# A change to a kernel

A Trainium2 kernel in Tile. Each change is traced through the code before it is run; then its result is given, and at the end why.

## The inputs

From the reference program:

~~~python
D_MODEL = 2048
BATCH = 1
SEQ = 256
DEPTH = 1
RET_HEADS = 4
RET_HEAD_DIM = 256
RET_WIDTH = RET_HEADS * RET_HEAD_DIM
RET_CHUNK = 128
RET_ROPE_THETA = 10000.0
MOBA_HEADS = 8
MOBA_HEAD_DIM = 128
MOBA_WIDTH = MOBA_HEADS * MOBA_HEAD_DIM
MOBA_BLOCK = 256
MOBA_TOPK = 3
MOBA_Q_CHUNK = 64
ROPE_THETA = 500000.0
ROT_DIM = MOBA_HEAD_DIM // 4
D_FF = 5632
CONV_WIDTH = 3
EPS = 1e-6
IN_SIZES = (RET_WIDTH, RET_WIDTH, RET_WIDTH, RET_WIDTH,
            MOBA_WIDTH, MOBA_WIDTH, MOBA_WIDTH,
            D_MODEL, D_MODEL)
IN_TOTAL = sum(IN_SIZES)
kernel_name = "hybrid_retention_moba_convffn"
_drawn_inputs = setup_inputs
def setup_inputs(seed: int = 0) -> dict:
    key = jax.random.key(seed)
    ks = jax.random.split(key, 14)
    f32 = jnp.float32
    def normal(k, shape, scale):
        return jax.random.normal(k, shape, f32) * scale
    def gain(k, shape):
        return 1.0 + 0.05 * jax.random.normal(k, shape, f32)
    return {
        "x": jax.random.normal(ks[0], (BATCH, SEQ, D_MODEL), f32),
        "attn_norm_w": gain(ks[1], (DEPTH, D_MODEL)),
        "w_in": normal(ks[2], (DEPTH, D_MODEL, IN_TOTAL), D_MODEL ** -0.5),
        "ret_norm_w": gain(ks[3], (DEPTH, RET_WIDTH)),
        "w_ret_up": normal(ks[4], (DEPTH, RET_WIDTH, D_MODEL), RET_WIDTH ** -0.5),
        "w_moba_up": normal(ks[5], (DEPTH, MOBA_WIDTH, D_MODEL), MOBA_WIDTH ** -0.5),
        "w_out": normal(ks[6], (DEPTH, D_MODEL, D_MODEL), D_MODEL ** -0.5),
        "ffn_norm_w": gain(ks[7], (DEPTH, D_MODEL)),
        "w_ffn_up": normal(ks[8], (DEPTH, D_MODEL, 2 * D_FF), D_MODEL ** -0.5),
        "conv_w": normal(ks[9], (DEPTH, CONV_WIDTH, 2 * D_FF), CONV_WIDTH ** -0.5),
        "conv_b": normal(ks[10], (DEPTH, 2 * D_FF), 0.01),
        "w_ffn_down": normal(ks[11], (DEPTH, D_FF, D_MODEL), D_FF ** -0.5),
        "final_norm_w": gain(ks[12], (D_MODEL,)),
    }
def setup_inputs(seed=0):
    import zlib
    import numpy as np
    out = dict(_drawn_inputs(seed))
    spreads = {}
    factors = {'ret_norm_w': 3.491, 'conv_b': 8.0}
    for name, (base, spread) in spreads.items():
        noise = np.random.default_rng([zlib.crc32(name.encode()), seed]).standard_normal(out[name].shape)
        drawn = base * np.exp(spread * noise) if base else spread * noise
        out[name] = __import__('jax').numpy.asarray(drawn.astype(out[name].dtype))
    for name, factor in factors.items():
        out[name] = (out[name] * factor).astype(out[name].dtype)
    return out
~~~

## The kernel

This version passes the check below. Parts that the changes do not touch are left out, as marked.

~~~python
import functools
from contextlib import ExitStack
import numpy as np
import concourse.bass as bass
import concourse.tile as tile
from concourse import mybir
from concourse._compat import with_exitstack
F32 = mybir.dt.float32
F32R = mybir.dt.float32r
AF = mybir.ActivationFunctionType
OP = mybir.AluOpType
AX = mybir.AxisListType
PSUM = bass.MemoryType.PSUM
P = 128
S = 256
NT = S // P
D = 2048
KD = D // P
RH, RD = 4, 256
MH, MD = 8, 128
DFF = 5632
NFB = DFF // P
CW = 512
# ... lines 24 to 26 left out
NVEC = V_CONV + 4 * 2 * NFB
RAW_BUFS, PART_BUFS = 4, 4
def pieces_in():
    rw, mw = RH * RD, MH * MD
    rq, rk, rv, rg = 0, rw, 2 * rw, 3 * rw
    mq = 4 * rw
    mk, mv = mq + mw, mq + 2 * mw
    gr = mq + 3 * mw
    gm = gr + D
    out = []
    for hg in range(2):
        for hp in range(2):
            h = 4 * hg + 2 * hp
            out.append(("mqk", h, [(b + MD * x, MD) for x in (h, h + 1) for b in (mk, mq)]))
            if hp == 0:
                out.append(("mv", hg, [(mv + CW * hg, CW)]))
    for hg in range(2):
        vg = [("rv", hg, [(rv + CW * hg, CW)]), ("rg", hg, [(rg + CW * hg, CW)])]
        qk = [("rqk", h, [(rk + RD * h, RD), (rq + RD * h, RD)]) for h in (2 * hg, 2 * hg + 1)]
        out += qk + vg if hg else vg + qk
    gates = [(("gr", c, [(gr + CW * c, CW)]), ("gm", c, [(gm + CW * c, CW)])) for c in range(D // CW)]
    return out, gates
def plan():
    first, gates = pieces_in()
    groups = [(k, n, "w_in", cols, D) for k, n, cols in first]
    for c in range(D // CW):
        for k, n, cols in gates[c]:
            groups.append((k, n, "w_in", cols, D))
        groups.append(("um", c, "w_moba_up", [(CW * c, CW)], MH * MD))
        groups.append(("ur", c, "w_ret_up", [(CW * c, CW)], RH * RD))
    for c in range(D // CW):
        groups.append(("wo", c, "w_out", [(CW * c, CW)], D))
    for f in range(0, NFB, 2):
        cols = [(b + P * x, P) for x in (f, f + 1) for b in (0, DFF)]
        groups.append(("up", f, "w_ffn_up", cols, D))
    for c in range(D // CW):
        groups.append(("dn", c, "w_ffn_down", [(CW * c, CW)], DFF))
    return groups
SEVEN = ((4, 5, 7, 8, 10, 11, 13, 14, 16, 17), (2, 3, 5, 6, 8, 9, 11, 12, 14, 15))
SEVEN_K = ((0, 1, 2, 3, 4, 5, 6, 7, 8, 9), (4, 5, 6, 7, 2, 3, 8, 9, 0, 1))
IN_PLACE = (4, 7, 10, 13, 16)
SUMS_IN_UP = (6, 10, 12, 16, 20, 24, 28, 32, 36, 38)
SUMS_FROM = {1: (2, "xb2"), 4: (4, "xb1"), 5: (3, "ua"), 6: (5, "xb1"), 7: (6, "q1"), 8: (7, "q1"), 10: (8, "wb"),
# ... lines 70 to 76 stand in the diff
    for i in range(n):
        k = where.index(i) if i in where else rest.pop(0)
        out.append((i in where, [(g, k) for g in first]))
    return out
def middle():
    out = []
    for c in range(D // CW):
        out += paired([("gr", c), ("gm", c)], SEVEN_GATES[c], KD // 2)
        for g in (("um", c), ("ur", c)):
            out += [(False, [(g, k), (g, k + 1)]) for k in (0, 2)]
    for p in range(2):
        out += paired([("wo", 2 * p), ("wo", 2 * p + 1)], SEVEN_OUT[p], KD // 2)
    return out
def down():
    out = []
    for p, where in enumerate(SEVEN):
        c = 2 * p
        rest = list(range(len(where), NFB // 4 * 2))
        for i in range(NFB // 2):
            if p == 1 and i == NFB // 2 - 4:
                for d in (c, c + 1):
                    out += [(False, [(rest[j], d), (rest[j + 1], d)]) for j in (0, 2)]
                break
            k = SEVEN_K[p][where.index(i)] if i in where else rest.pop(0)
            out.append((i in where, [(k, c), (k, c + 1)]))
    return out
@with_exitstack
def block(ctx: ExitStack, tc: tile.TileContext, a):
# ... lines 105 to 107 left out
    rp = ctx.enter_context(tc.tile_pool(name="rp", bufs=1, side="right"))
    wp = ctx.enter_context(tc.tile_pool(name="wp", bufs=1))
    wq = ctx.enter_context(tc.tile_pool(name="wq", bufs=1))
    ps = ctx.enter_context(tc.tile_pool(name="ps", bufs=1, space=PSUM))
    banks = ExitStack()
    spare = {"att": banks.enter_context(tc.tile_pool(name="psa", bufs=1, space=PSUM))}
# ... lines 114 to 122 stand in the diff
    wts = a["wts"]
    n_halves = wts.shape[0]
    at_half, order = {}, []
    for kind, n, _, _, rows in groups:
        at_half[kind, n] = sum(r for *_, r in groups[:len(at_half)]) // 256
    for kind, n, _, _, rows in groups:
        if kind == "gr" and n == 0:
            order += [at_half[g] + k for _, two in middle() for g, k in two]
        if kind == "up" or len(order) < at_half["gr", 0]:
# ... lines 132 to 158 stand in the diff
    def load(n, *some):
        if n < n_halves:
            if n not in raws:
                raws[n] = rp.tile([P, 2 * CW], F32, name="raw", bufs=RAW_BUFS)
            if n - 1 in ready:
                nc.sync.dma_start(raws[n][:, :CW], wts[order[n], :, :CW])
                nc.sync.dma_start(raws[n][:, CW:], differences[ready[n - 1], :, 3 * CW:])
# ... lines 166 to 171 stand in the diff
                parts[n] = [wp.tile([P, 2 * CW], F32R, name=x, bufs=PART_BUFS) for x in ("whi", "wlo")]
            for w in some or spans(n):
                split2(parts[n][0][:, w], parts[n][1][:, w], raws[n][:, w])
            if not some or some[0] == spans(n)[-1]:
                raws.pop(n)
                load(n + RAW_BUFS)
    def split2(hi, lo, full, scale=None):
        if scale is None:
            nc.scalar.activation(hi, full, AF.Copy)
            nc.vector.tensor_sub(lo, full, f32(hi))
        else:
            nc.scalar.activation(hi, full, AF.Copy, scale=scale)
            nc.vector.scalar_tensor_tensor(lo, full, scale, f32(hi), op0=OP.mult, op1=OP.subtract)
    stream, between = [], []
    def mm(out, a, b, to=between, **kw):
        to.append(lambda: nc.tensor.matmul(out, a, b, **kw))
# ... lines 188 to 199 left out
    def flip(out, full):
        between.append(lambda: nc.tensor.transpose(out, full, ident))
    def issue():
        middle = len(stream) // 2
        for one_mm in stream[:middle] + between + stream[middle:]:
# ... lines 205 to 211 left out
    def second_pair():
        if "up" not in spare:
            banks.close()
            spare.pop("att")
            spare["up"] = banks.enter_context(tc.tile_pool(name="psu", bufs=1, space=PSUM))
        return spare["up"].tile([P, 2, 512], F32, name="acc2", bufs=2)
    def pair(ap):
        return ap.rearrange("p (a t) -> p a t", a=2)
    def twice(ap):
        return ap[:, None, :].to_broadcast([ap.shape[0], 2, ap.shape[1]])
# ... lines 222 to 228 left out
    def across(r):
        t = att("across")
        for j in range(NT):
# ... lines 232 to 234 left out
    def spawn(task, *args, after=0):
        def stages():
            for _ in range(after):
                yield
            rest = task(*args)
            if rest is not None:
                yield from rest
        tasks.append(stages())
    def run_tasks():
        for g in list(tasks):
            try:
                next(g)
            except StopIteration:
                tasks.remove(g)
# ... lines 249 to 253 left out
    mhalf = sb.tile([P, NT], F32, name="mhalf")
    nc.gpsimd.memset(mhalf, -0.5)
    xtiles = []
    for i, n in enumerate((4, 4, 2, 6)):
        x = px.tile([P, n, 2, S], F32R, name=f"xb{i}", bufs=1)
        xtiles += [x[:, j:j + 2] for j in range(0, n, 2)]
    xb = [xtiles[k // 2][:, k % 2] for k in range(KD)]
    xh, xl = [[x[:, i, :] for x in xb] for i in range(2)]
    ot = {k: px.tile([P, 8, S], F32R, name="ot" + k) for k in ("rh", "rl", "mh", "ml")}
    orows = a["out"].rearrange("(t p) d -> p t d", p=P)
    xrows = a["x"].rearrange("(t p) d -> p t d", p=P)
    p0 = pool(right, "p0", "right")
    p1 = pool(left, "p1")
    k1 = {}
    big = {}
    xts, big["xt"] = {}, {}
    def load_x(k, n=4):
        if k % 8 == 0:
            x = big["xt"][k // 8] = wq.tile([P, 2, D // 2], F32, name="xt", tag=f"q{k // 8}", bufs=1)
# ... lines 273 to 275 left out
    def part_x(k):
        for j in range(k, min(k + 2, KD)):
            split2(xh[j], xl[j], xts[j // 4][:, j % 4, :], vec[:, V_ATTN + j:V_ATTN + j + 1])
            if k == 0:
                part(0, spans(0)[j])
    def setup():
        cst = {}
        def fetch(*names):
            for name in names:
                p = a[name].shape[0]
                cst[name] = p0.tile([p, a[name].shape[1]], F32, name=name)
                nc.sync.dma_start(cst[name], a[name])
        for _ in range(3):
            yield
        sums = p0.tile([P, NT, 2], F32, name="sums")
# ... lines 291 to 315 left out
        nc.vector.reduce_sum(ss, sums, axis=AX.X)
# ... lines 317 to 330 left out
    def keep_v(fulls, vh, vl):
        for t, full in enumerate(fulls):
            split2(vh[:, t], vl[:, t], full.rearrange("p (h d) -> p h d", h=vh.shape[2]), k1["r1"][:, t:t + 1])
    swap16 = [(i + 16) % 32 for i in range(32)]
    def summed(acc, name):
        full = p1.tile([P, 2, S], F32, name=name, tag="full", bufs=2)
# ... lines 337 to 339 left out
    def moba(full, h):
        sw = p1.tile([32, 2, S], F32, name="sw", tag="tmp", bufs=2)
        nc.vector.stream_shuffle(sw, full[:32], swap16)
        nc.vector.tensor_mul(full, full, twice(k1["mcos"]))
        nc.vector.tensor_mul(sw, sw, twice(k1["msin"]))
        nc.vector.tensor_add(full[:32], full[:32], sw)
        yield
        both = p1.tile([P, 2, 2, S], F32R, name="mkq", tag="kq", bufs=4)
        kh, kl = both[:, 0], both[:, 1]
        split2(kh, kl, full)
        yield
# ... lines 351 to 353 left out
        yield
        st = p1.tile([P, 3, 2], F32, name="st", bufs=2)
        pe = p1.tile([P, 384], F32, name="pe", bufs=2)
        rows = (slice(0, P), slice(P, 384))
        own = s[:, :512].rearrange("p (t k) -> p t k", k=S)[:, :, :P]
        nc.vector.tensor_add(own, own, twice(k1["mask"]))
        for t, w in enumerate(rows):
            nc.vector.tensor_reduce(st[:, 0, t:t + 1], s[:, w], axis=AX.X, op=OP.max, negate=True)
        nc.vector.tensor_scalar_mul(st[:, 1, :], st[:, 0, :], MD ** -0.5)
        yield
        for t, w in enumerate(rows):
            nc.scalar.activation(pe[:, w], s[:, w], AF.Exp, scale=MD ** -0.5, bias=st[:, 1, t:t + 1],
                                 accum_out=st[:, 2, t:t + 1])
        ri = p1.tile([P, 2], F32, name="ri", bufs=2)
        nc.vector.reciprocal(ri, st[:, 2, :])
        for t, w in enumerate(rows):
            nc.vector.tensor_scalar_mul(pe[:, w], pe[:, w], ri[:, t:t + 1])
        yield
# ... lines 372 to 375 left out
        yield
        th = p1.tile([P, 384], F32R, name="th", bufs=2)
        tl = p1.tile([P, 384], F32R, name="tl", bufs=2)
        split2(th, tl, pt[:, :384])
        yield
        o = att("o")
        vh, vl = now["mv", h // 4]
        v = [[x[:, t, h % 4, :] for x in (vh, vl)] for t in range(NT)]
        mm3(o[:, :S], *v[0], th[:, :S], tl[:, :S], True, False)
        mm3(o[:, P:S], *v[1], th[:, S:], tl[:, S:], False, True)
        yield
        split2(ot["mh"][:, h, :], ot["ml"][:, h, :], o[:, :S])
    def retention(fulls, h):
        hv = slice((h % 2) * RD, (h % 2 + 1) * RD)
        hs, ls = [], []
        for full in fulls:
            b = p1.tile([P, 2, S], F32, name="rb", tag="tmp", bufs=2)
            for i in range(2):
                nc.vector.tensor_mul(b[:, i, :], full[:, 1 - i, :], k1["rsin"][:, i, :])
            nc.vector.tensor_mul(full, full, twice(k1["rcos"]))
            nc.vector.tensor_add(full, full, b)
        yield
        for full in fulls:
            both = p1.tile([P, 2, 2, S], F32R, name="rkq", tag="kq", bufs=4)
            hs.append(both[:, 0])
            ls.append(both[:, 1])
            split2(hs[-1], ls[-1], full)
        yield
# ... lines 404 to 409 left out
        yield
        full = p1.tile([P, 384], F32, name="sd", tag="pe", bufs=2)
        nc.vector.tensor_mul(full[:, :S], s[:, :S], k1["decay"][:, h, :])
        rest = p1.tile([P, 2, P], F32, name="rest", bufs=1)
        nc.vector.tensor_mul(rest, pair(s[:, S:]), twice(k1["decay"][:, h, :P]))
        nc.vector.tensor_add(full[:, S:], rest[:, 0, :], rest[:, 1, :])
        yield
        th = p1.tile([P, 384], F32R, name="rth", tag="th", bufs=2)
        tl = p1.tile([P, 384], F32R, name="rtl", tag="tl", bufs=2)
        split2(th, tl, full)
        for _ in range(5 if h == 2 else 1):
            yield
        vh, vl = now["rv", h // 2]
        o = att("ro")
        v = [[x[:, t, h % 2, :] for x in (vh, vl)] for t in range(NT)]
        mm3(o[:, :RD], th[:, :P], tl[:, :P], *v[0], True, True)
        mm3(o[:, RD:], th[:, P:S], tl[:, P:S], *v[0], True, False)
        mm3(o[:, RD:], th[:, S:], tl[:, S:], *v[1], False, True)
        yield
        ss = p1.tile([P, NT], F32, name="rss", bufs=2)
        on = p1.tile([P, NT, RD], F32, name="on", **({"tag": "full", "bufs": 2} if h == 3 else {"bufs": 1}))
        for t in range(NT):
            nc.scalar.activation(on[:, t, :], o[:, t * RD:(t + 1) * RD], AF.Square, accum_out=ss[:, t:t + 1])
        r = rsqrt("rr", ss, RD)
        for _ in range(1 + h // 2):
            yield
        gate = now["rg", h // 2]
        for t in range(NT):
            nc.vector.scalar_tensor_tensor(on[:, t, :], o[:, t * RD:(t + 1) * RD], r[:, t:t + 1], gate[:, t, hv],
                                           op0=OP.mult, op1=OP.mult)
        yield
        tr = att("tr")
        for i in range(2):
            for t in range(NT):
                w = slice(i * P, (i + 1) * P)
                flip(tr[:, i * S + t * P:i * S + (t + 1) * P], on[:, t, w])
        yield
        ks = [(2 * h + i, tr[:, i * S:(i + 1) * S], vec[:, V_RET + 2 * h + i:V_RET + 2 * h + i + 1]) for i in range(2)]
        for k, full, w in ks:
            nc.scalar.activation(ot["rh"][:, k, :], full, AF.Copy, scale=w)
# ... lines 450 to 455 stand in the diff
                w = slice((2 * b + i) * P, (2 * b + i + 1) * P)
                for t in range(NT):
                    flip(two[b][:, i * S + t * P:i * S + (t + 1) * P], full[:, t, w])
        yield
        for b in range(2):
            k = 4 * c + 2 * b
# ... lines 462 to 467 stand in the diff
                    split2(xh[k + i], xl[k + i], two[b][:, i * S:(i + 1) * S],
                           vec[:, V_FFN + k + i:V_FFN + k + i + 1])
    def x2_half(pool_x, tag):
        return pool_x.tile([P, NT, 2 * CW], F32, name="x2", tag=tag, bufs=1)
    def x2_of(c, n=1):
        return big["x2"][c // 2][:, :, c % 2 * CW:(c % 2 + n) * CW]
    def squares(c):
        x2 = x2_of(c)
        for t in range(NT):
            nc.scalar.activation(big["junk"], x2[:, t, :], AF.Square, accum_out=big["ss2"][:, t, c:c + 1])
    def second_norm():
        ss = sb.tile([P, NT], F32, name="ss2t")
        nc.vector.reduce_sum(ss, big["ss2"], axis=AX.X)
        r = rsqrt("r2", ss, D)
        yield
        b = across(r)
        yield
        big["r2b"] = sb.tile([P, S], F32, name="r2b")
        nc.vector.tensor_copy(big["r2b"], b)
    def ffn_slot(f):
        if f < 8:
            return ot["rh"][:, f, :], ot["rl"][:, f, :]
        if f < 16:
            return ot["mh"][:, f - 8, :], ot["ml"][:, f - 8, :]
        return big["gh"][:, f - 16, :], big["gl"][:, f - 16, :]
    def ffn(acc, f):
# ... lines 494 to 497 left out
        nc.vector.tensor_mul(u[:, :, 2:], y, twice(big["r2b"]))
        yield
        cv = [vec[:, V_CONV + 4 * (f + j * NFB):V_CONV + 4 * (f + j * NFB) + 4] for j in range(2)]
# ... lines 501 to 506 left out
        yield
# ... lines 508 to 510 left out
        yield
        split2(*ffn_slot(f), g)
    def finish(acc, t, more):
# ... lines 514 to 520 left out
        if more is None:
# ... lines 522 to 524 left out
        for i, v in enumerate(pieces):
            nc.vector.tensor_add(v, more[i], v)
            sq = flat(big["got"][1])[:, (2 * t + i) * half:(2 * t + i + 1) * half]
# ... lines 528 to 547 left out
    def opened(kind, n):
        if kind in ("mv", "rv"):
            if kind == "mv":
                now[kind, n] = [ot["m" + x][:, 4 * n:4 * n + 4, :].rearrange("p h (t d) -> p t h d", t=NT) for x in "hl"]
            else:
                now[kind, n] = [ot["r" + x][:, 4 * n:4 * n + 4, :].rearrange("p (h t) d -> p t h d", t=NT) for x in "hl"]
        elif kind == "rg":
            now[kind, n] = p1.tile([P, NT, CW], F32, name="gate", bufs=1)
        if kind == "rv" and n == 1:
# ... lines 557 to 573 stand in the diff
            if kind == "mv":
                both = p1.tile([P, NT, CW], F32, name="vfull", tag="gate", bufs=1)
                fulls = [both[:, t, :] for t in range(NT)]
            else:
                fulls = [p1.tile([P, CW], F32, name="vfull", tag="full", bufs=2) for _ in range(NT)]
            for t, full in enumerate(fulls):
                nc.scalar.activation(full, acc[:, t, :], AF.Copy)
            spawn(keep_v, fulls, *now[kind, n], after=0 if kind == "rv" else 1 if n else 3)
        elif kind == "rg":
            for t in range(NT):
                nc.scalar.activation(now[kind, n][:, t, :], acc[:, t, :], AF.Silu, scale=k1["r1"][:, t:t + 1])
        elif kind == "mqk":
            for x, t in enumerate((acc, more)):
                spawn(moba, summed(t, "mfull"), n + x, after=5 + x if n == 0 else 2 * x)
        elif kind == "rqk":
            spawn(retention, [summed(t, "rfull") for t in (acc, more)], n)
        elif kind == "up":
# ... lines 591 to 596 stand in the diff
                big["wb"] = pf.tile([P, 2, CW], F32, name="room", tag="wb", bufs=1)
                ua, ub = (pf.tile([P, n * S + 4], F32, name=x, bufs=1) for x, n in (("ua", 4), ("ub", 6)))
                y1, u1 = ua[:, :2 * S], ua[:, 2 * S:]
                u0, y0 = ub[:, :2 * S + 4], ub[:, 2 * S + 4:4 * S + 4]
# ... lines 601 to 607 left out
    idle = p1.tile([P, 2, S], F32, name="idle", tag="tmp", bufs=2)
    nc.vector.memset(idle[:, 0, :], 0.0)
    t = att("idle")
    for _ in range(5):
# ... lines 612 to 627 left out
    def wide_products(accs, k0, halves, nk, blocks):
        tiles = [(k0 + 2 * h + j, hl, b, slice(j * CW + b * P, j * CW + (b + 1) * P))
                 for h, hl in enumerate(halves) for j in range(2) for b in blocks]
        for kt, (hi, _), b, w in tiles:
            mm(accs[b], hi[:, w], xb[kt], start=kt == 0, stop=False, to=stream)
        for kt, (_, lo), b, w in tiles:
            mm(accs[b][:, :S], lo[:, w], xh[kt], start=False, stop=kt == nk - 1, to=stream)
    def seven_parts(n, tt, th, tl):
        r, q = raws.pop(n), raws.pop(n + 1)
        b11, b21, b12, b22 = r[:, :CW], r[:, CW:], q[:, :CW], q[:, CW:]
        for i in range(2):
            parts[n + i] = [wp.tile([P, 2 * CW], F32R, name=x, bufs=PART_BUFS) for x in ("whi", "wlo")]
        nc.vector.tensor_sub(tt[0], b22, b21)
        nc.vector.tensor_sub(b22, b22, b12)
        nc.vector.tensor_sub(tt[1], b12, tt[0])
# ... lines 643 to 655 stand in the diff
        f = 2 * k
        if kind in ("gr", "gm"):
            return [xtiles[k][:, :, x, :] for x in range(2)]
        if kind in ("um", "ur", "wo"):
            tiles = [big["m" + x][f // 4] if kind == "wo" else ot[kind[1] + x] for x in "hl"]
            if kind == "wo":
                f %= 4
            return [x[:, f:f + 2, :] for x in tiles]
        if f < 16:
            x = "rm"[f // 8]
            return ot[x + "h"][:, f % 8:f % 8 + 2, :], ot[x + "l"][:, f % 8:f % 8 + 2, :]
        return big["gh"][:, f - 16:f - 14, :], big["gl"][:, f - 16:f - 14, :]
    def sums_tile(pool_k, tag):
        return pool_k.tile([P, 2, 4, P], F32R, name="s", tag=tag, bufs=1)
    def gate_sums(k):
        if k % 2 == 0:
            big.setdefault("sums", []).append(wq.tile([P, 2, 2, 4, P], F32R, name="s", tag=f"q{k // 2}", bufs=1))
        return big["sums"][k // 2][:, k % 2]
    def seven_sums(k, out, kind="dn"):
        ah, al = two_blocks(k, kind)
        room = big["room"]
        x, sums = room[0].rearrange("p (k t) -> p k t", k=2), room[1].rearrange("p (i t) -> p i t", i=4)
        nc.vector.tensor_add(x, f32(ah), f32(al))
        nc.vector.tensor_add(sums[:, 0, :], x[:, 0, P:], x[:, 1, P:])
        nc.vector.tensor_sub(sums[:, 2, :], x[:, 1, P:], x[:, 1, :P])
        nc.vector.tensor_sub(sums[:, 1, :], sums[:, 0, :], x[:, 1, :P])
        nc.vector.tensor_sub(sums[:, 3, :], x[:, 0, :P], sums[:, 1, :])
        big["s", kind, k] = out
        hi, lo = out[:, 0], out[:, 1]
        nc.scalar.activation(hi, sums, AF.Copy)
        nc.vector.tensor_sub(lo, sums, f32(hi))
    def get_sums(k, tag):
        if tag in ("xb1", "q1"):
            if k % 2 == 0:
                big[tag] = (px if tag == "xb1" else wq).tile([P, 2, 2, 4, P], F32R, name="s", tag=tag, bufs=1)
            s = big[tag][:, k % 2]
        else:
            s = sums_tile(px if tag == "xb2" else big["pf"], tag)
        big["s", "dn", k] = s
        nc.sync.dma_start(f32(s).rearrange("p a i t -> p (a i t)"), sums_kept[k])
    def get_differences(j):
        n = sevens[j] if j < len(sevens) else None
        if n in ready:
            nc.sync.dma_start(flat(big["got"][j % 2]), differences[ready[n], :, :3 * CW])
    def split_differences(j, th, tl):
        split2(th, tl, big["got"][j % 2])
        get_differences(j + 2)
    def seven_products(xs, sums, t124, accs, halves):
# ... lines 704 to 707 left out
        ss = [[sums[:, x, i, :] for x in range(2)] for i in range(4)]
        t1, t2, t4 = t124
# ... lines 710 to 712 left out
    def plain_products(two, xs_of, accs, halves):
        some = []
        for (k, j), (hi, lo) in zip(two, halves):
            xs = xs_of(k)
            for kk in range(2):
                w = slice(kk * CW, (kk + 1) * CW)
                some += [(accs.bank((t, j)), functools.partial(accs.edges, (t, j)),
                          *(x[:, kk, t * P:(t + 1) * P] for x in xs), hi[:, w], lo[:, w]) for t in range(NT)]
        all3(some)
    class Banks:
        def __init__(self, main, extra, slots):
            self.main, self.extra, self.left = main, extra, {}
            for seven, two in slots:
                keys = [(0, 0), (0, 1), (1, 0), "e0", "e1", "e2", "e3"] if seven else [
                    (t, j) for j in two for t in range(NT) for _ in range(2)]
# ... lines 728 to 730 left out
        def bank(self, key):
            if isinstance(key, str):
# ... lines 733 to 741 left out
    def gathered(banks_of, c, v):
        e = [banks_of.bank(f"e{i}") for i in range(4)]
        (x11, x12), (x21, x22) = [[x2_of(c + j)[:, t, :] for j in range(2)] for t in range(NT)]
        nc.scalar.activation(v, e[2], AF.Copy)
        nc.vector.tensor_add(x11, e[0], x11)
        nc.vector.tensor_add(v, e[0], v)
        nc.vector.tensor_add(x12, x12, v)
        nc.vector.tensor_add(x12, e[1], x12)
        yield
        nc.vector.tensor_add(v, e[3], v)
        nc.vector.tensor_add(x21, x21, v)
        nc.vector.tensor_add(x22, x22, v)
        nc.vector.tensor_add(x22, e[1], x22)
    def gates_gathered(banks_of, sr, sm):
        e = [banks_of.bank(f"e{i}") for i in range(4)]
        nc.scalar.activation(sr[:, 0, :], e[0], AF.Copy)
        nc.vector.tensor_add(sm[:, 0, :], e[2], sr[:, 0, :])
        nc.vector.tensor_add(sr[:, 1, :], e[3], sm[:, 0, :])
        nc.vector.tensor_add(sm[:, 1, :], e[1], sr[:, 1, :])
        nc.vector.tensor_add(sm[:, 0, :], e[1], sm[:, 0, :])
    def gates_done(banks_of, sr, sm):
        for j, out in enumerate((sr, sm)):
            for t in range(NT):
                nc.vector.tensor_add(out[:, t, :], banks_of.bank((t, j)), out[:, t, :])
                nc.scalar.activation(out[:, t, :], out[:, t, :], AF.Sigmoid, scale=k1["r1"][:, t:t + 1])
    def times(two, out):
        for t in range(NT):
            nc.vector.tensor_mul(out[:, t, :], two[t], out[:, t, :])
    def summed_up(two, c):
        for t in range(NT):
            x2 = x2_of(c)[:, t, :]
            nc.vector.tensor_add(x2, two[t], x2)
# ... lines 774 to 782 stand in the diff
            if out:
                q = i - 48
            kind = two[0][0][0]
            if i == 0:
                at = Banks([fa, fb], [], [(sv, (0, 1)) for sv, _ in slots[i:i + 8]])
            elif i == 4:
                z = [att("z") for _ in range(4)]
                fc, r = z[:2], [z[3], z[2]]
                at.extra = [fc[0], *r, fc[1]]
            elif not out and q == 0:
                at = Banks([fa, fb], [fc[0], *r, fc[1]], [(sv, (0, 1)) for sv, _ in slots[i:i + 8]])
            elif not out and q in (8, 10):
                at = Banks([r if q == 8 else fa], [], [(False, (0, 0))] * 2)
            elif out and q % 8 == 0:
                at = Banks(*(([fc, r], fa + fb) if q else ([fa, fb], fc + r)),
# ... lines 798 to 803 stand in the diff
            if out and q in (3, 4, 8, 9):
                h, t = q // 8, (q - 3) % 5
                nc.sync.dma_start(big["x2"][h][:, t, :], xrows[:, t, 2 * CW * h:2 * CW * (h + 1)])
            if out and q % 8 == SEVEN_OUT[q // 8][-1] + 2:
                for _ in gather:
                    pass
                if q > 8:
                    turned = [flips(x2_of(j), bank, j, False)
                              for j, bank in enumerate((fa, fb))]
                    for g in turned:
                        next(g)
            elif out and q == 15:
                for g in turned:
                    for _ in g:
                        pass
            elif not out and q == SEVEN_GATES[c][-1] + 1:
                gates_gathered(at, sr, sm)
# ... lines 821 to 839 stand in the diff
                nc.vector.tensor_add(sr, sr, sm)
                last_sr = sr
# ... lines 842 to 853 stand in the diff
                        spawn(flips, last_sr, fc, c - 1, True)
                elif q == 10:
                    times(r, sm)
                if q == 7:
# ... lines 858 to 864 stand in the diff
                        summed_up(bank, j)
                        spawn(squares, j, after=1)
            run_tasks()
            halves = [parts.pop(2 * slot + h) for h in range(2)]
            if seven:
                k = two[0][1]
                seven_products(two_blocks(k, kind), big["s", "wo" if out else "gr", k], t124, at, halves)
            else:
# ... lines 873 to 881 stand in the diff
        for j in (2, 3):
            spawn(squares, j)
        spawn(second_norm, after=1)
        return slot
    def added(acc, c, squares=True):
        x3 = x2_of(c)
        nc.vector.tensor_add(x3, acc, x3)
        if squares:
            yield
            for t in range(NT):
                nc.scalar.activation(acc[:, t, :], x3[:, t, :], AF.Square, accum_out=big["ss3"][:, t, c:c + 1])
    def weighted(c, n):
        x3 = x2_of(c, n)
        wf = big["wf"][:, c * CW:(c + n) * CW]
        nc.vector.tensor_mul(x3, x3, wf[:, None, :].to_broadcast([P, NT, n * CW]))
    def down_slots(slot):
        slots = down()
# ... lines 899 to 905 stand in the diff
        done = 0
        for i, (seven, where) in enumerate(slots):
            p, q = divmod(i, per)
            if p == 0 and q == 3:
                tiles[1] = [second_pair(), second_pair()]
            if q == 0:
                at = Banks([two_of(x) for x in tiles[p]], [], [
                    (sv, [d - 2 * p for _, d in two]) for sv, two in slots[p * per:(p + 1) * per - 2 * p]])
            if q == 3 - p:
                at.extra = [y for x in tiles[1 - p] for y in two_of(x)]
            n = 2 * (slot + 1)
            next_seven = i + 1 < len(slots) and slots[i + 1][0]
# ... lines 918 to 924 stand in the diff
                part(n + 1)
                if next_seven and not seven:
                    split_differences(done, th, tl)
            if i == 3:
                big["got"][1] = big["pf"].tile([P, 3, CW], F32, name="got", tag="ub", bufs=1)
                get_differences(1)
            if i in SUMS_FROM:
                get_sums(*SUMS_FROM[i])
            if p == 0 and q == 1:
                big["x2"] = [x2_half(px, "xb0"), None]
            if i in RELOADS:
                h, t = divmod(RELOADS.index(i), 2)
                if h and not t:
                    big["x2"][1] = x2_half(px, "xb1")
                nc.sync.dma_start(big["x2"][h][:, t, :], orows[:, t, 2 * CW * h:2 * CW * (h + 1)])
            if q == SEVEN[p][-1] + 1:
                spawn(gathered, at, 2 * p, v)
            if p == 1 and q == WEIGHTS_AT:
                big["wf"] = wq.tile([P, NT, 2 * CW], F32, name="wf", tag="q1", bufs=1)
# ... lines 944 to 954 left out
            halves = [parts.pop(2 * slot + h) for h in range(2)]
            if seven:
                k = where[0][0]
                seven_products(two_blocks(k), big["s", "dn", k], t124, at, halves)
                issue()
            elif p == 1 and q >= per - 2:
                if q == per - 2:
                    held = list(zip(where, halves))
                else:
                    held += zip(where, halves)
                    for t in range(NT):
                        acc = tiles[0][t][:, 0, :]
                        whole = len(held) - t
                        for h, ((k, d), (hi, lo)) in enumerate(held[:whole]):
# ... lines 969 to 973 left out
                        for (k, d), (hi, lo) in held[whole:]:
                            for b, out in enumerate(ends):
# ... lines 976 to 981 left out
            else:
                plain_products([(k, d - 2 * p) for k, d in where], two_blocks, at, halves)
                issue()
            if next_seven and seven:
                split_differences(done, th, tl)
            done += next_seven
            slot += 1
            if p == 0 and q == per - 1:
                assert not tasks, len(tasks)
                for d in range(2):
                    spawn(added, tiles[0][d], d)
    def products(kind, n, act, accs, kc, halves, tokens, nk):
        if len(accs) == 4:
            if kind == "up" and n > 0:
                wide_products(accs, 4 * kc, halves, nk, range(4))
            elif slot < 3:
                for h in range(2):
                    wide_products(accs, 4 * kc + 2 * h, halves[h:h + 1], nk, range(4))
            else:
                for blocks in ((0, 1), (2, 3)):
                    wide_products(accs, 4 * kc, halves, nk, blocks)
            return
        for h, (hi, lo) in enumerate(halves):
            for j in range(2):
                kt = 4 * kc + 2 * h + j
                begin, end = kt == 0, kt == nk - 1
                xs = [x[kt] for x in act]
                w = slice(j * CW, (j + 1) * CW)
                for t in tokens:
                    tok = slice(t * P, (t + 1) * P)
# ... lines 1012 to 1017 stand in the diff
        if kind in ("gr", "gm", "um", "ur", "wo", "dn"):
            continue
        nk = rows // P
        act = opened(kind, n)
        two_banks = second_pair if kind == "up" and n % 4 else first_pair
        acc = two_banks()
        accs = [acc[:, t, :] for t in range(NT)]
        more = two_banks() if kind in ("mqk", "rqk", "up") else None
        if more is not None:
            accs += [more[:, t, :] for t in range(NT)]
        for kc in range(nk // 4):
# ... lines 1029 to 1035 stand in the diff
            if kind == "up" and n == 2:
                h, t = divmod(kc, 2)
                nc.sync.dma_start(orows[:, t, 2 * CW * h:2 * CW * (h + 1)], big["x2"][h][:, t, :])
            if kind == "up" and n in SUMS_IN_UP and kc in (1, 3):
                k = SUMS_IN_UP.index(n)
                if kc == 3:
                    nc.sync.dma_start(sums_kept[k], f32(big["s4"]).rearrange("p a i t -> p (a i t)"))
                else:
# ... lines 1044 to 1058 stand in the diff
            slot += 1
        closed(kind, n, acc, more)
    assert slot == down_at and not makers
    big["t"] = px.tile([P, 6, CW], F32R, name="t", tag="xb3", bufs=1)
    down_slots(slot)
    assert not tasks and not between
    right.close()
    left.close()
    banks.close()
def stream(inputs):
    out = []
    for _, _, name, cols, rows in plan():
        w = inputs[name].reshape(rows, -1)
        w = np.concatenate([w[:, c:c + n] for c, n in cols], axis=1)
        out.append(w.reshape(rows // 256, 2, P, CW).transpose(0, 2, 1, 3).reshape(-1, P, 2 * CW))
# ... lines 1074 to 1093 left out
def kernel(**inputs):
# ... lines 1095 to 1101 left out
    conv = conv.reshape(4, 2 * NFB, P).transpose(2, 1, 0).reshape(P, -1)
    ins = {
        "wts": stream(arr),
        "x": x,
        "xT": x.T.reshape(KD, P, S).transpose(1, 0, 2),
# ... lines 1107 to 1122 left out
~~~

## The check

Each version is built for the chip and then run in the instruction-level simulator with its race detector on. The run must end, and the outputs must be finite and agree with the reference within bounds. A version can fail by a data race, a semaphore race, a deadlock, NaN or inf, wrong values, a read of memory that it has not written, or a refusal by the build. The simulator fills memory that was never written with NaN and refuses most reads of bytes that still belong to an earlier tile. Tile gives a tile its slot at its first write; tiles of one tag take their slots in the order in which the code first writes them, while other ready work may be reordered; a deadlock over slots is found when the kernel is built. The race detector takes semaphore waits and drains, with what follows from them, as order. Queue order serves between TensorE's matmuls and transposes, except in the row-tile case below; on another engine it does not order a compute instruction's write after an earlier compute instruction's read, whatever the distance. It also counts as data races, when nothing orders them, two engines on one PSUM bank and 32-partition quadrant, reads included; two matmuls from different row tiles of one tiling mode into one bank and quadrant; and two Pool instructions in which different Q7 cores both read or both write the same 16 partitions, the cores being counted from each operand's start partition. A wait on an engine's compute instruction covers its earlier compute instructions. Most reads of SBUF or PSUM bytes last written under another tensor's name are refused, padding included.

## Change 1, to the kernel above

~~~diff
--- before.py
+++ after.py
@@ -70,7 +70,9 @@
              11: (9, "wa"), 31: (0, "xb2"), 32: (1, "ua")}
 RELOADS, WEIGHTS_AT = (9, 12, 33, 34), 11
 PAD = 8
-SEVEN_GATES, SEVEN_OUT = ((4, 6), (0, 2, 4, 6), (0, 2, 4, 6), (0, 2, 4, 6)), ((3, 5), (2, 4))
+SEVEN_GATES, SEVEN_OUT = ((4, 5, 6),) + ((0, 2, 4, 5, 6),) * 3, ((3, 5), (2, 4))
+GATES_AT, SUMS_AT_ONCE = 56, (4, 14, 16, 26, 28, 38, 40)
+PREPARED_AT = (6, 7, 19, 23, 27, 31, 34, 35, 39, 43, 47)
 def paired(first, where, n):
     rest = list(range(len(where), n))
     out = []
@@ -114,9 +116,11 @@
     px = ctx.enter_context(tc.tile_pool(name="px", bufs=1))
     left, right = ExitStack(), ExitStack()
     dr = ctx.enter_context(tc.tile_pool(name="dr", bufs=1, space=bass.MemoryType.DRAM))
+    above = ExitStack()
     ctx.enter_context(tc.manual_schedule())
     def pool(stack, name, side="left"):
         return stack.enter_context(tc.tile_pool(name=name, bufs=1, side=side))
+    rt = pool(above, "rt", "right")
     def f32(ap):
         return ap.bitcast(F32)
     raws, parts = {}, {}
@@ -132,27 +136,30 @@
             order += range(at_half[kind, n], at_half[kind, n] + rows // 256)
     order += [at_half["dn", c] + k for _, two in down() for k, c in two]
     down_at = n_halves // 2 - NFB
-    ready = [i for i, (seven, _) in enumerate(down()) if seven and i not in IN_PLACE]
-    ready = {2 * (down_at + i): j for j, i in enumerate(ready)}
+    ready = [GATES_AT + i for i, (seven, two) in enumerate(middle())
+             if seven and two[0][0][0] == "gr" and i not in SUMS_AT_ONCE]
+    assert len(ready) == len(PREPARED_AT)
+    ready += [down_at + i for i, (seven, _) in enumerate(down()) if seven and i not in IN_PLACE]
+    ready = {2 * i: j for j, i in enumerate(ready)}
     differences = dr.tile([len(ready), P, 4 * CW], F32, name="differences")
     sums_kept = dr.tile([len(SUMS_IN_UP), P, 2 * CW], F32, name="sums_kept")
     def flat(tile):
         return tile.rearrange("p a b -> p (a b)")
-    def make_ready(j):
+    def make_ready(j, b, waits):
         n = next(n for n, i in ready.items() if i == j)
-        b = wq.tile([P, 4, CW], F32, name="b", tag=f"q{j % 2}", bufs=1)
-        for h in range(2):
-            nc.sync.dma_start(flat(b[:, 2 * h:2 * h + 2, :]), wts[order[n + h]])
-        for _ in range(3):
-            yield
-        nc.vector.tensor_sub(b[:, 1:4:2, :], twice(b[:, 3, :]), b[:, 1:3, :])
-        yield
-        nc.vector.tensor_sub(b[:, 2, :], b[:, 2, :], b[:, 1, :])
-        yield
-        nc.vector.tensor_sub(b[:, 0, :], b[:, 0, :], b[:, 2, :])
-        yield
-        yield
-        nc.sync.dma_start(differences[j], flat(b))
+        def fetch():
+            for h in range(2):
+                nc.sync.dma_start(flat(b[:, 2 * h:2 * h + 2, :]), wts[order[n + h]])
+        steps = [
+            fetch,
+            lambda: nc.vector.tensor_sub(b[:, 1:4:2, :], twice(b[:, 3, :]), b[:, 1:3, :]),
+            lambda: nc.vector.tensor_sub(b[:, 2, :], b[:, 2, :], b[:, 1, :]),
+            lambda: nc.vector.tensor_sub(b[:, 0, :], b[:, 0, :], b[:, 2, :]),
+            lambda: nc.sync.dma_start(differences[j], flat(b))]
+        for step, wait in zip(steps, waits + (0,)):
+            step()
+            for _ in range(wait):
+                yield
     def spans(n):
         step = CW if n < 1 else 2 * CW
         return [slice(c, c + step) for c in range(0, 2 * CW, step)]
@@ -166,6 +173,21 @@
                 return
             for w in some or spans(n):
                 nc.sync.dma_start(raws[n][:, w], wts[order[n], :, w])
+    got = []
+    def get_gate(j):
+        if j < len(PREPARED_AT):
+            if j < 2:
+                got.append(rt.tile([P, 4, CW], F32, name="got", tag=("pa", "pb")[j], bufs=1))
+            nc.sync.dma_start(flat(got[j % 2][:, :3, :]), differences[j, :, :3 * CW])
+    def split_gate(n, th, tl):
+        j = ready[n]
+        full = got[j % 2][:, :3, :]
+        if isinstance(th, list):
+            for i in range(3):
+                split2(th[i], tl[i], full[:, i, :])
+        else:
+            split2(th, tl, full)
+        get_gate(j + 2)
     def part(n, *some):
         if n < n_halves:
             if n not in parts:
@@ -450,6 +472,13 @@
         for k, full, w in ks:
             nc.vector.scalar_tensor_tensor(ot["rl"][:, k, :], full, w, f32(ot["rh"][:, k, :]),
                                            op0=OP.mult, op1=OP.subtract)
+    def renew_x():
+        x = px.tile([P, 6, 2, S], F32R, name="xb3", bufs=1)
+        for j in range(3):
+            xtiles[5 + j] = x[:, 2 * j:2 * j + 2]
+        for k in range(10, KD):
+            xb[k] = xtiles[k // 2][:, k % 2]
+            xh[k], xl[k] = xb[k][:, 0, :], xb[k][:, 1, :]
     def flips(full, two, c, gates):
         for b in range(2):
             for i in range(2):
@@ -462,6 +491,7 @@
             if gates:
                 if len(big["mh"]) == c:
                     big["mh"].append(big["pm"].tile([P, 4, S], F32R, name="mgh3", tag="room", bufs=1))
+                    big["ml"].append(big["pm"].tile([P, 4, S], F32R, name="mgl3", tag="g4", bufs=1))
                 split2(*(big["m" + x][c][:, 2 * b:2 * b + 2, :] for x in "hl"), pair(two[b]))
             else:
                 for i in range(2):
@@ -557,17 +587,17 @@
             right.close()
             big["pg"] = pool(right, "pg", "right")
         return xh, xl
-    def gated():
-        return [big["pg"].tile([P, NT, CW], F32, name="s" + x, bufs=1 + (x == "r")) for x in "rm"]
+    def gated(c):
+        return [big[pg].tile([P, NT, CW], F32, name=name, bufs=1) for pg, name in (
+            ("pg" if c % 2 == 0 else "pg2", f"sr{c % 2}"), ("pg", "sm"))]
     def middle_pool():
         assert not tasks, len(tasks)
         left.close()
         pm = big["pm"] = pool(left, "pm")
+        big["pg2"] = pool(right, "pg2", "right")
         for x in "hl":
-            big["m" + x] = [pm.tile([P, 4, S], F32R, name=f"mg{x}{c}") for c in range(4 - (x == "h"))]
+            big["m" + x] = [pm.tile([P, 4, S], F32R, name=f"mg{x}{c}") for c in range(3)]
         big["room"] = two_of(pm.tile([P, 2, CW], F32, name="room"))
-        big["tt"] = pm.tile([P, 3, CW], F32, name="tt")
-        big["junk"] = pm.tile([P, CW], F32, name="junk")
         big["th"], big["tl"] = (pm.tile([P, 3, CW], F32R, name="t" + x) for x in "hl")
     def closed(kind, n, acc, more):
         if kind in ("mv", "rv"):
@@ -591,6 +621,8 @@
             if n == 0:
                 assert not tasks, len(tasks)
                 left.close()
+                right.close()
+                above.close()
                 pf = big["pf"] = pool(left, "pf")
                 big["gh"], big["gl"] = (pf.tile([P, NFB - 16, S], F32R, name="g" + x) for x in "hl")
                 big["s4"] = sums_tile(pf, "wa")
@@ -643,13 +675,16 @@
         nc.vector.tensor_sub(tt[2], b11, tt[1])
         split2(*parts[n], r)
         split2(*parts[n + 1], q)
-        if isinstance(th, list):
+        if len(tt) == 3:
+            th, tl = [turned_round(x if isinstance(x, list) else three(x)) for x in (th, tl)]
             for one in zip(th, tl, tt):
                 split2(*one)
         else:
             split2(th, tl, tt[3])
         for i in range(2):
             load(n + i + RAW_BUFS)
+    def turned_round(x):
+        return [x[1], x[2], x[0]]
     def three(tile):
         return [tile[:, x, :] for x in range(3)]
     def two_blocks(k, kind="dn"):
@@ -774,9 +809,10 @@
     def middle_slots(slot):
         slots = middle()
         fa, fb = two_of(first_pair()), two_of(first_pair())
-        sr, sm = gated()
+        sr, sm = gated(0)
         t124 = [two_of(p1.tile([P, 2, CW], F32R, name="t", tag="kq", bufs=4)) for _ in range(3)]
         th, tl = [list(x) for x in zip(*t124)]
+        t124 = turned_round(t124)
         for i, (seven, two) in enumerate(slots):
             c, q = divmod(i, 12)
             out = i >= 48
@@ -798,6 +834,9 @@
                            [(sv, (0, 1)) for sv, _ in slots[i:i + 8]])
             if out and q == 3:
                 right.close()
+                po = pool(right, "po", "right")
+                big["junk"] = po.tile([P, CW], F32, name="junk")
+                v = po.tile([P, CW], F32, name="v")
                 big["x2"] = [x2_half(wq, f"q{i}") for i in range(2)]
                 for k in ("ss2", "ss3"):
                     big[k] = sb.tile([P, NT, 4 + (k == "ss3")], F32, name=k)
@@ -821,19 +860,22 @@
             if i == 8:
                 middle_pool()
                 th, tl = big["th"], big["tl"]
-                t124 = list(zip(three(th), three(tl)))
+                t124 = turned_round(list(zip(three(th), three(tl))))
             n = 2 * (slot + 1)
             if q == 0 and seven:
                 times(r, sr)
-            if i + 1 < len(slots) and slots[i + 1][0]:
-                if i < 8:
-                    tt = [p1.tile([P, CW], F32, name="tt", tag=x, bufs=2) for x in ("tmp", "tmp", "full")]
+            if i + 1 < len(slots) and slots[i + 1][0] and n not in ready:
+                if out:
+                    tt = got[0][:, :3, :]
+                    tt = turned_round(three(tt)) + [tt]
                 else:
-                    tt = three(big["tt"]) + [big["tt"]]
+                    tt = [got[0][:, 3, :], got[1][:, 3, :], big["room"][0]]
                 seven_parts(n, tt, th, tl)
             else:
                 part(n)
                 part(n + 1)
+                if n in ready and not seven:
+                    split_gate(n, th, tl)
             if i and q == 0:
                 if not seven:
                     times(r, sr)
@@ -842,12 +884,15 @@
                 if out:
                     spawn(flips, sr, fc, c - 1, True, after=1)
                 else:
-                    sr, sm = gated()
+                    sr, sm = gated(c)
             if not out:
-                if c == 1 and q == 2:
-                    seven_sums(3, big["sums"][1][:, 1], "gr")
+                if c == 0 and q in (1, 9, 10):
+                    k = (1, 9, 10).index(q) + 2
+                    seven_sums(k, gate_sums(k) if k < 4 else sums_tile(big["pm"], "g4"), "gr")
                 if c == D // CW - 1 and q >= 10:
-                    seven_sums(q - 10, sums_tile(big["pm"], f"s{q - 8}"), "wo")
+                    if q == 10:
+                        big["out"] = px.tile([P, 3, 2, 4, P], F32R, name="s", tag="xb3", bufs=1)
+                    seven_sums(q - 10, big["out"][:, q - 10], "wo")
                 if q == 8:
                     gates_done(gates, sr, sm)
                     if c:
@@ -858,7 +903,7 @@
                     gates = at
             else:
                 if q % 8 == SEVEN_OUT[q // 8][-1] + 1:
-                    gather = gathered(at, q // 8 * 2, big["pm"].tile([P, CW], F32, name="v", bufs=1))
+                    gather = gathered(at, q // 8 * 2, v)
                     next(gather)
                 if q == 8:
                     for j, bank in enumerate((fa, fb)):
@@ -873,9 +918,12 @@
                 js = (0, 0) if two[0][0] == two[1][0] else (0, 1)
                 plain_products([(k, j) for (_, k), j in zip(two, js)], lambda k: two_blocks(k, kind), at, halves)
             issue()
+            if n in ready and seven:
+                split_gate(n, th, tl)
             slot += 1
             if not out and q == 11:
                 r, fa, fb, fc = fa, fb, fc, r
+        renew_x()
         for j, bank in ((2, fc), (3, r)):
             summed_up(bank, j)
             spawn(flips, x2_of(j), bank, j, False, after=j - 2)
@@ -899,7 +947,7 @@
         per = len(slots) // 2
         tiles = [[first_pair(), first_pair()], None]
         th, tl = [big["t"][:, x:x + 3, :] for x in (0, 3)]
-        t124 = [list(zip(three(th), three(tl)))[x] for x in (1, 2, 0)]
+        t124 = turned_round(list(zip(three(th), three(tl))))
         room = wq.tile([P, 4, CW], F32, name="got", tag="q0", bufs=1)
         v = room[:, 3, :]
         big["got"] = [room[:, :3, :], None]
@@ -918,7 +966,7 @@
             if next_seven and n not in ready:
                 assert not seven
                 full = big["got"][done % 2]
-                seven_parts(n, [three(full)[x] for x in (1, 2, 0)] + [full], th, tl)
+                seven_parts(n, turned_round(three(full)) + [full], th, tl)
                 get_differences(done + 2)
             elif i + 1 < len(slots):
                 part(n)
@@ -1012,6 +1060,9 @@
                     mm3(accs[t], xs[0][:, tok], xs[1][:, tok], hi[:, w], lo[:, w], begin, end, to=stream)
     sevens = [2 * (down_at + i) for i, (seven, _) in enumerate(down()) if seven]
     slot, makers = 0, []
+    fetched_at = {}
+    for j, at in enumerate(PREPARED_AT):
+        fetched_at[max(at - 3, PREPARED_AT[j - 2] + 2 if j > 1 else 0)] = j
     for kind, n, _, _, rows in groups:
         if kind == "gr" and n == 0:
             slot = middle_slots(slot)
@@ -1029,7 +1080,7 @@
             for h in range(2):
                 part_x(4 * slot + 4 + 2 * h)
                 part(2 * slot + 2 + h)
-            if kind == "rg" and n == 1 and kc > 0:
+            if kind == "rg" and n == 1 and kc in (1, 2):
                 if kc == 1:
                     big["room"] = [p1.tile([P, CW], F32, name="room", tag=x, bufs=2) for x in ("tmp", "full")]
                 seven_sums(kc - 1, gate_sums(kc - 1), "gr")
@@ -1044,15 +1095,24 @@
                     big["room"] = two_of(big["wb"])
                     seven_sums(k, big["s4"])
             run_tasks()
+            if slot in fetched_at:
+                j = fetched_at[slot]
+                b = rt.tile([P, 4, CW], F32, name="b", tag=("pa", "pb")[j % 2], bufs=1)
+                makers.append(make_ready(j, b, (PREPARED_AT[j] - slot, 0, 0, 1)))
             if kind == "up":
                 j, at = divmod(2 * n + kc - 8, 5)
-                if at == 0 and j in ready.values():
-                    makers.append(make_ready(j))
-                for one in list(makers):
-                    if next(one, makers) is makers:
-                        makers.remove(one)
-                if n == NFB - 2 and kc > 1:
-                    get_sums(kc - 2, ("wb", "wa")[kc - 2])
+                j += len(PREPARED_AT)
+                if at == 0 and j >= len(PREPARED_AT) and j in ready.values():
+                    b = wq.tile([P, 4, CW], F32, name="b", tag=f"q{(j - len(PREPARED_AT)) % 2}", bufs=1)
+                    makers.append(make_ready(j, b, (3, 1, 1, 2)))
+            for one in list(makers):
+                if next(one, makers) is makers:
+                    makers.remove(one)
+            if slot == GATES_AT - 1:
+                get_gate(0)
+                get_gate(1)
+            if kind == "up" and n == NFB - 2 and kc > 1:
+                get_sums(kc - 2, ("wb", "wa")[kc - 2])
             halves = [parts.pop(2 * slot + h) for h in range(2)]
             products(kind, n, act, accs, kc, halves, range(NT), nk)
             issue()
~~~

### Trace

1. Inventory, hunk by hunk.
- Constants: `SEVEN_GATES` becomes (4,5,6) and three times (0,2,4,5,6); new `GATES_AT`, `SUMS_AT_ONCE`, `PREPARED_AT`.
- New right-side pool `rt` in its own stack `above`.
- `ready` and DRAM `differences` now cover gate slots as well; `make_ready` takes its tile and wait counts.
- New `got`, `get_gate`, `split_gate` on rt tags pa/pb.
- `renew_x` re-creates px tag xb3; `mgl3` goes on pm tag g4.
- `gated(c)`: tags sr0 and sm in pg, sr1 in pg2. `middle_pool` drops tt, junk and one ml tile, and opens pg2.
- `closed` for up 0 also closes `right` and `above`.
- `turned_round` reorders t1, t2, t4 everywhere.
- `middle_slots`: scratch from `got` and room, junk and v in a new pool po, gate sums moved, `big["out"]` on xb3.
- Main loop: makers start from `fetched_at`; first `get_gate` calls at slot 55.

2. Counts. The first 14 groups have 2048/512 = 4 slots each, so gates start at slot 56 = `GATES_AT`. Each c has 8+2+2 = 12 slots. Gate sevens: 4,5,6; 12,14,16,17,18; 24,26,28,29,30; 36,38,40,41,42. Removing `SUMS_AT_ONCE` leaves 5,6,12,17,18,24,29,30,36,41,42, which is 11, as is `len(PREPARED_AT)`. The assert holds.

3. Can two makers collide on pa or pb? The `fetched_at` keys are 3,4,16,20,24,28,31,33,36,40,44, all distinct. With waits `(PREPARED_AT[j] - slot, 0, 0, 1)`, the subtractions run at slot PREPARED_AT[j] and the DMA out one slot later. j=0 ends at 7 and j=2 starts at 16. The tightest are j=6, out at 35, with j=8 at 36, and j=5, out at 32, with j=7 at 33. No tile of a tag is first written ahead of a later access to its predecessor. The last write, j=10, is at 48; `get_gate(0)` is traced at 55. The up makers have waits (3,1,1,2), the old yields exactly, and `j >= len(PREPARED_AT)` keeps negative quotients out.

4. Do the differences land in the order that the products expect? In `make_ready`, b1 = b22-b21, b3 = b22-b12, b2 = b12-b1, b0 = b11-b2. With tt0 = b22-b21, tt1 = b12-tt0, tt2 = b11-tt1, the first three rows are [tt2, tt0, tt1]. `split_gate` puts them in th[0..2]. `t124 = turned_round(t124)` gives t1=th[1]=tt0, t2=th[2]=tt1, t4=th[0]=tt2. In `seven_parts` with three tt, th is turned too, so th[1]=tt0, th[2]=tt1, th[0]=tt2. For out slots, `turned_round(three(tt)) + [tt]` puts tt2 in row 0, and the whole tile is split. All paths agree. The raw b22 half is replaced in `load` by `differences[..., 3 * CW:]`, which is b22-b12, as `seven_parts` makes in place.

5. Consecutive sevens share one th/tl. At i=4, slot 5 is ready and slot 4 is seven, so its split runs after `issue()`; likewise 5→6, 16→17, 17→18. Before the plain predecessors 11, 23 and 35 the split comes earlier, when no product needs th. The slots made at once (4,14,16,...) all have plain predecessors. The write-after-read waits on TensorE are Tile's, since th tiles are tracked. Closed.

6. `got` scratch. `tt = [got[0][:, 3, :], got[1][:, 3, :], big["room"][0]]`: row 3 is never filled by `get_gate`, but `tensor_sub(tt[0], ...)` and `tensor_sub(tt[1], ...)` write before reading. Rows 0 to 2 keep the prefetched differences. In out, `got[0][:, :3, :]` is overwritten from i=50; j=10 sits in got[0] and was split at i=41, and `get_gate(12)` does nothing. Free by then.

7. Room in p1 now lives from slot 53 to i=3, slot 59. Does another tile of tmp or full get stuck? Room takes one full slot at 53. Retention h=3, spawned after slot 47, reaches `on` (tag full, bufs 2) at slot 54; that takes the slot of the second vfull, finished by `keep_v` at 52. The old tt allocations on tmp/full are gone, and no printed later tile of these tags is written before `left.close()` at i=8. No slot cycle.

8. Gate sums. k=0,1 at slots 53,54; k=2 at i=1 (wq q1), needed at i=6; k=3 at i=9, needed at 17; k=4 at i=10 on g4, needed at 18. By i=9 room is the pm tile. `gate_sums(3)` is called after `gate_sums(2)` appended its tile, so index 1 exists. Each precedes its first reader.

9. Tag xb3. `big["out"]` is 3·2·4·128 = 3072 elements, equal to 6·2·256. It is first written at i=46; the last gate product on xtiles[5..7] issues at i=43. Its last reader is seven slot i=60. `renew_x` runs after the loop, before `spawn(flips, ...)` for j=2,3, which write k=8..15; the earlier flips write only k=0..7. Since `xh[k]`, `xl[k]` and `xb[k]` are replaced inside the lists, the later readers see the new tile. Up slot 2 reads k=8..11, split at up slot 1; slot 3 reads 12..15, split at slot 2. `big["t"]` follows much later on the same tag.

10. Tag g4: sums k=4 last read at i=42; `mgl3` first written at i=50; first read as k=6 in slot 54. Room's last use is the "wo" sums at i=47, before `mgh3` at 50.

11. sr0/sr1: c=2 first writes sr0 at i=31, while the flips of c=0's sr0 fall inside c=1. The flips of c=3 run at i=49 and 50, before `right.close()` at i=51. junk and v come from po, opened there; the first gather is at q=6 and squares come later. po and rt close in `closed` for up 0, after `assert not tasks`. Right-side order is rp, rt, then p0/pg/pg2/po, so closing `right` then `above` is last-in first-out.

12. Space. In the pm phase: tt 6, junk 2, v 2, s2/s3 8, ml3 4 KiB go; g4 4 and rt 16 KiB come, so it shrinks by 2 KiB. pg plus pg2 stay 12 KiB. In the p1 phase rt adds 16 KiB and pg loses 4, a growth of 12 KiB. The Trainium skill's SBUF page gives about 208 KiB usable. Printed tiles there come to roughly 206 KiB, but lines 249 to 253 and 291 to 330 hide others and p0, so the total cannot be formed. This stays the main open risk.

13. Deadlock on the sync queue: `get_gate(j + 2)` waits for a split, which waits for matmuls of an already issued slot; these need raws and `differences` loaded earlier. Every wait points back in program order.

14. Weighing: no order, shape or value fault follows from the printed lines. The riskiest new access is the read of `differences` in `get_gate`, closed by the makers finishing at slot 48 against the `slot == GATES_AT - 1` test. A pass is forecast, with a space refusal as the main alternative.

Verdict before the run: it passes the check (chance of passing: 77 in 100).

### Result

The version passed the check. It also gave the right result on a Trainium2 chip.

## Why change 1 passed

A near version deadlocked:

~~~text
DeadlockException: Deadlock detected!
Tile b_6159 (needed by I-6160, InstDMACopy from kernel.py::152) is waiting for a slot of tag 'q1' of pool 'wq' (bufs=1); all of that tag's slots are held by x2_5422.
If the tiles on a line above must be live at the same time, raise bufs= for their tag or give some of them another tag.
  line 1179, in kernel: with tile.TileContext(nc) as tc:
~~~

From that version to this one:

~~~diff
--- before.py
+++ after.py
@@ -1103,5 +1103,5 @@
                 j, at = divmod(2 * n + kc - 8, 5)
                 j += len(PREPARED_AT)
-                if at == 0 and j in ready.values():
+                if at == 0 and j >= len(PREPARED_AT) and j in ready.values():
                     b = wq.tile([P, 4, CW], F32, name="b", tag=f"q{(j - len(PREPARED_AT)) % 2}", bufs=1)
                     makers.append(make_ready(j, b, (3, 1, 1, 2)))
~~~

The easiest place to break is the up-slot trigger. `divmod(2 * n + kc - 8, 5)` goes negative for the first two up groups. At n=0, kc=3 it is divmod(-5, 5) = (-1, 0), so `at == 0`. It is the only such slot: n=0 with kc 0 to 2 gives `at` 2 to 4, and n=2 gives 1 to 4.

Before the change, j = -1 was not in `ready.values()`. Now `j += len(PREPARED_AT)` makes it 10, a real gate entry. Without `j >= len(PREPARED_AT)` a stray maker starts with tag `q{(10 - 11) % 2}`, which is q1.

That tag is held by the second half from `x2_half(wq, f"q{i}")`. Its printed stores, `nc.sync.dma_start(orows...` under `n == 2`, come later in the code and on the same queue as `fetch`, so the release likely stands behind the waiting load. The message names this pair: b_6159 waits for q1 of wq, held by x2_5422. The rule, from the message and Tile's slot order: under `manual_schedule`, on a queue that it orders, a bufs=1 tag cannot take a new tile whose first write precedes the old tile's last use on the same queue.

With the test, the first up maker is j=11 at n=4, kc=0, after the x2 stores.

The trace in hindsight. The forecast was right. No step that bears on the result is false; one figure in step 12 is.

Step 3 decided it, with "`j >= len(PREPARED_AT)` keeps negative quotients out". It did not work out that -1 becomes 10, a valid entry, nor that q1 still holds x2, so the reason was left half told. Recounted and correct: the 11 prepared slots, the keys 3 to 44 in `fetched_at`, the last write at 48, and the 3072 elements on xb3.

Step 12's "Printed tiles there come to roughly 206 KiB" does not recount: with pg open, the tiles whose shapes are printed come to about 192 KiB, so the rest was a guess about left-out lines. The passing build settles that the tiles fit. It also bears out step 13, which found no cycle on the sync queue.

To carry over. When a change shifts an index so that values which used to miss a membership test now hit it, run the earliest trips, negative quotients included, and check which tile then holds the tag that a stray hit would take.
